# A change to a kernel

A Trainium2 kernel in raw Bass. Each change is traced through the code before it is run; then its result is given, and at the end why.

## The inputs

From the reference program:

~~~python
D_MODEL = 2048
BATCH = 1
SEQ = 512
DEPTH = 1
GLA_HEADS = 4
GLA_DK = D_MODEL // 16
GLA_DV = D_MODEL // 8
GLA_KEY_WIDTH = GLA_HEADS * GLA_DK
GLA_VAL_WIDTH = GLA_HEADS * GLA_DV
GLA_GATE_RANK = 16
GLA_TAU = 16.0
GLA_CHUNK = 64
CONV_WIDTH = D_MODEL // 2
CONV_KERNEL = 31
MIX_WIDTH = GLA_VAL_WIDTH + CONV_WIDTH
IN_WIDTH = 2 * GLA_KEY_WIDTH + 2 * GLA_VAL_WIDTH + GLA_GATE_RANK + 2 * CONV_WIDTH
SPLIT_Q = GLA_KEY_WIDTH
SPLIT_K = 2 * GLA_KEY_WIDTH
SPLIT_V = 2 * GLA_KEY_WIDTH + GLA_VAL_WIDTH
SPLIT_R = 2 * GLA_KEY_WIDTH + 2 * GLA_VAL_WIDTH
SPLIT_A = 2 * GLA_KEY_WIDTH + 2 * GLA_VAL_WIDTH + GLA_GATE_RANK
PEER_HEADS = 8
PEER_NKEYS = 128
PEER_EXPERTS = PEER_NKEYS * PEER_NKEYS
PEER_QDIM = 256
PEER_TOPK = 16
PEER_BLOCK = 128
LN_EPS = 1e-5
DEEPNORM_ALPHA = (2.0 * DEPTH) ** 0.25
DEEPNORM_BETA = (8.0 * DEPTH) ** -0.25
kernel_name = "hymba_gla_conformer_peer_deepnorm"
_drawn_inputs = setup_inputs
def setup_inputs(seed: int = 0) -> dict:
    key = jax.random.key(seed)
    ks = jax.random.split(key, 20)
    def nrm(k, shape, scale):
        return jax.random.normal(k, shape, jnp.float32) * scale
    return {
        "x": nrm(ks[0], (BATCH, SEQ, D_MODEL), 1.0),
        "w_in": nrm(ks[1], (DEPTH, D_MODEL, IN_WIDTH), D_MODEL ** -0.5),
        "w_a2": nrm(ks[2], (DEPTH, GLA_GATE_RANK, GLA_KEY_WIDTH), GLA_GATE_RANK ** -0.5),
        "b_a": nrm(ks[3], (DEPTH, GLA_KEY_WIDTH), 0.1),
        "gla_norm_g": 1.0 + nrm(ks[4], (DEPTH, GLA_VAL_WIDTH), 0.02),
        "conv_w": nrm(ks[5], (DEPTH, CONV_KERNEL, CONV_WIDTH), CONV_KERNEL ** -0.5),
        "conv_b": nrm(ks[6], (DEPTH, CONV_WIDTH), 0.02),
        "conv_ln_g": 1.0 + nrm(ks[7], (DEPTH, CONV_WIDTH), 0.02),
        "conv_ln_b": nrm(ks[8], (DEPTH, CONV_WIDTH), 0.02),
        "w_out": nrm(ks[9], (DEPTH, MIX_WIDTH, D_MODEL), DEEPNORM_BETA * MIX_WIDTH ** -0.5),
        "ln1_g": 1.0 + nrm(ks[10], (DEPTH, D_MODEL), 0.02),
        "ln1_b": nrm(ks[11], (DEPTH, D_MODEL), 0.02),
        "w_q": nrm(ks[12], (DEPTH, D_MODEL, PEER_HEADS * PEER_QDIM), D_MODEL ** -0.5),
        "sub_k1": nrm(ks[13], (DEPTH, PEER_HEADS, PEER_NKEYS, PEER_QDIM // 2), (PEER_QDIM // 2) ** -0.5),
        "sub_k2": nrm(ks[14], (DEPTH, PEER_HEADS, PEER_NKEYS, PEER_QDIM // 2), (PEER_QDIM // 2) ** -0.5),
        "u_tab": nrm(ks[15], (DEPTH, PEER_EXPERTS, D_MODEL), D_MODEL ** -0.5),
        "v_tab": nrm(ks[16], (DEPTH, PEER_EXPERTS, D_MODEL), DEEPNORM_BETA),
        "ln2_g": 1.0 + nrm(ks[17], (DEPTH, D_MODEL), 0.02),
        "ln2_b": nrm(ks[18], (DEPTH, D_MODEL), 0.02),
    }
def setup_inputs(seed=0):
    import zlib
    import numpy as np
    out = dict(_drawn_inputs(seed))
    spreads = {}
    factors = {'gla_norm_g': 3.402,
     'conv_ln_g': 2.992,
     'conv_ln_b': 3.311,
     'ln2_g': 2.824,
     'ln2_b': 2.842}
    for name, (base, spread) in spreads.items():
        noise = np.random.default_rng([zlib.crc32(name.encode()), seed]).standard_normal(out[name].shape)
        drawn = base * np.exp(spread * noise) if base else spread * noise
        out[name] = __import__('jax').numpy.asarray(drawn.astype(out[name].dtype))
    for name, factor in factors.items():
        out[name] = (out[name] * factor).astype(out[name].dtype)
    return out
~~~

## The kernel

This version passes the check below. Parts that the changes do not touch are left out, as marked.

~~~python
from contextlib import ExitStack
import numpy as np
import concourse.bass as bass
from concourse import mybir
from concourse.alu_op_type import AluOpType as ALU
F32 = mybir.dt.float32
F32R = mybir.dt.float32r
U32 = mybir.dt.uint32
I32 = mybir.dt.int32
ACT = mybir.ActivationFunctionType
AX = mybir.AxisListType
P = 128
T = 512
D = 2048
KT = D // P
TB = T // P
CHUNK = 1024
HALF = CHUNK // P
HEADS = 4
DV = 256
GC = 64
NGC = T // GC
TAPS = 31
CT = 8
PH = 8
NK = 128
TOPK = 16
NRAW = 4
NSPLIT = 2
GRP = 8
NGRP = NK // GRP
TILES_IN = 1 + 10 * HEADS
TILES_OUT = KT
TILES_Q = 2 * PH
C_IN = 2 * TILES_IN
C_OUT = 2 * TILES_OUT
C_Q = 2 * TILES_Q
C_HEAD = C_IN + C_OUT + C_Q
C_GRP = 4 * GRP
C_ALL = C_HEAD + NGRP * C_GRP
TG = 64
NTG = T // TG
EPS = 1e-5
ALPHA = 2.0 ** 0.25
TAU = 16.0
LOWEST = -3.0e38
def build(nc, stream, xT, w_a2, b_a, conv_w, vecs_conv, gla_g, ln_vecs, sub_k, out):
    es = ExitStack()
    with es:
        def sem(name):
            return es.enter_context(nc.semaphore(name))
        def sb(name, shape, dt=F32, ctx=es):
            return ctx.enter_context(nc.sbuf_tensor(name, shape, dt))
        xhi = sb("xhi", [P, KT, T], F32R)
        xlo = sb("xlo", [P, KT, T], F32R)
        raw = sb("raw", [P, NRAW, CHUNK])
        whi = sb("whi", [P, NSPLIT, CHUNK], F32R)
        wlo = sb("wlo", [P, NSPLIT, CHUNK], F32R)
        ident = sb("ident", [P, P])
        iota = sb("iota", [P, P])
        lnv = sb("lnv", [P, 4, KT])
        subk = sb("subk", [P, TILES_Q, NK])
        keyT = sb("keyT", [P, 3, T])
        mean_of = sb("mean_of", [P, 3, P])
        rstd = sb("rstd", [P, T])
        eps_col = sb("eps_col", [P, 1])
        front = ExitStack()
        def fb(name, shape, dt=F32):
            return sb(name, shape, dt, front)
# ... lines 70 to 100 left out
        lsq = sb("lsq", [P, 2, T], F32, mid)
        hful = sb("hful", [P, 2, T], F32, mid)
        mid.close()
        ret = ExitStack()
        def rb(name, shape, dt=F32):
            return sb(name, shape, dt, ret)
        score = rb("score", [P, TILES_Q, TB, NK])
# ... lines 108 to 117 left out
        best = rb("best", [P, TB, PH * TOPK])
        pick = rb("pick", [P, PH * TOPK, TOPK])
        keyf = rb("keyf", [P, 3, TB, PH * TOPK])
        gsum = rb("gsum", [P, TB * PH, 1])
        gexp = rb("gexp", [P, TB, PH * TOPK])
        ret.close()
        gat = ExitStack()
        gstage = sb("gstage", [P, 2, NK, TG], F32, gat)
        hotL = sb("hotL", [P, 2, 4, P], F32, gat)
        hotR = sb("hotR", [P, 2, 4, P], F32, gat)
        gat.close()
        pee = ExitStack()
        acc = sb("acc", [P, KT, T], F32, pee)
        shi = sb("shi", [P, GRP, T], F32R, pee)
        slo = sb("slo", [P, GRP, T], F32R, pee)
        gtile = sb("gtile", [P, 4, T], F32, pee)
        act_u = sb("act_u", [P, 2, T], F32, pee)
        s_f = sb("s_f", [P, 2, T], F32, pee)
        ysq = sb("ysq", [P, 2, T], F32, pee)
        pee.close()
        ps = es.enter_context(nc.psum_tensor("ps", [P, 8, T], F32))
        gates = nc.dram_tensor("gates", (NTG, P, NK, TG), F32, kind="Internal").ap()
        raw_landed = [sem(f"raw_landed{s}") for s in range(NRAW)]
        hi_made, lo_made = sem("hi_made"), sem("lo_made")
        split_begun = sem("split_begun")
        chunk_used = sem("chunk_used")
# ... lines 144 to 170 left out
        act_turn = sem("act_turn")
        sc_sub, sc_exp = sem("sc_sub"), sem("sc_exp")
        keys_made, keys_turned, keys_copied = sem("keys_made"), sem("keys_turned"), sem("keys_copied")
        hots_made, g_done, g_copied = sem("hots_made"), sem("g_done"), sem("g_copied")
        gstored = [sem("gstored0"), sem("gstored1")]
        g_landed = [sem(f"g_landed{i}") for i in range(4)]
        acc_ready = sem("acc_ready")
        u_act, s_prod, s_hi, s_lo = sem("u_act"), sem("s_prod"), sem("s_hi"), sem("s_lo")
        part_done, part_read = sem("part_done"), sem("part_read")
        y_sum, y_store, y_out = sem("y_sum"), sem("y_store"), sem("y_out")
        out_stored = sem("out_stored")
        BA, GG, CB, CG, CBB = 0, HEADS, 3 * HEADS, 3 * HEADS + CT, 3 * HEADS + 2 * CT
        HQ, HK, HV0, HV1, HG0, HC0, HG1, HC1, HR0, HR1 = range(10)
        def kv_of(n):
            return ps[:, 2 + 2 * (n % 2) + n // 4, (n // 2 % 2) * DV:(n // 2 % 2 + 1) * DV]
        def tile_of(h, which):
            return 1 + 10 * h + which
        block = es.enter_context(nc.Block())
        @block.sync
        def _(sp):
            for i in range(4):
                half = conv_out if i < 2 else gla_out
                sp.dma_start(half[:, 4 * (i % 2):4 * (i % 2) + 4, :], xT[:, 4 * i:4 * i + 4, :]).then_inc(x_landed[i], 16)
            for c in range(NRAW):
                sp.dma_start(raw[:, c, :], stream[c]).then_inc(raw_landed[c], 16)
            body = stream[NRAW:NRAW + (C_HEAD - NRAW) // NRAW * NRAW].rearrange("(i s) p f -> i s p f", s=NRAW)
            with sp.Fori(0, (C_HEAD - NRAW) // NRAW) as i:
                for s in range(NRAW):
                    sp.wait_ge(lo_made, NRAW * i + s + 1)
                    sp.dma_start(raw[:, s, :], body[i, s]).then_inc(raw_landed[s], 16)
            done = NRAW + (C_HEAD - NRAW) // NRAW * NRAW
            for c in range(done, C_HEAD):
                sp.wait_ge(lo_made, c - NRAW + 1)
                sp.dma_start(raw[:, c % NRAW, :], stream[c]).then_inc(raw_landed[c % NRAW], 16)
            table = stream[C_HEAD:C_ALL].rearrange("(g h s) p f -> g h s p f", g=NGRP, s=2 * NRAW)
            gview = gates.rearrange("n p (g i e) t -> g i e p n t", g=NGRP, e=4)
            def load(g, i, s, gates_too):
                slot = (C_HEAD + s) % NRAW
                sp.wait_ge(lo_made, C_GRP * g + 2 * NRAW * i + (C_HEAD - NRAW + s + 1))
                sp.dma_start(raw[:, slot, :], table[g, i, s]).then_inc(raw_landed[slot], 16)
                if gates_too and s % 2 == 0:
                    e = s // 2
                    sp.wait_ge(s_prod, GRP * g + 4 * i + (e + 1))
                    sp.dma_start(gtile[:, e, :].rearrange("p (n t) -> p n t", t=TG), gview[g, i, e]).then_inc(g_landed[e], 16)
            for half in range(2):
                sp.wait_ge(gstored[half], 16 * NTG // 2)
            with sp.Fori(0, NGRP) as g:
                with sp.Fori(0, GRP // 4) as i:
                    for s in range(2 * NRAW):
                        load(g, i, s, True)
                with sp.Fori(GRP // 4, GRP // 2) as i:
                    for s in range(2 * NRAW):
                        load(g, i, s, False)
            for i in range(4):
                sp.wait_ge(y_out, 4 * i + 4)
                sp.dma_start(out[:, 4 * i:4 * i + 4, :], acc[:, 4 * i:4 * i + 4, :]).then_inc(out_stored, 16)
            sp.wait_ge(out_stored, 64)
        @block.gpsimd
        def _(pool):
            pool.memset(ident[:, :], 0.0)
            pool.memset(causal[:, :, :], 1.0)
            pool.memset(reset[:, :], 1.0)
            pool.memset(eps_col[:, :], EPS)
            pool.memset(mean_of[:, 0, :], 1.0 / DV)
            pool.memset(mean_of[:, 1, :], 1.0 / (CT * P))
            pool.memset(mean_of[:, 2, :], 1.0 / D)
            pool.iota(iota[:, :], pattern=[[1, P]], base=0, channel_multiplier=0,
                      allow_small_or_imprecise_dtypes=True).then_inc(consts, 1)
            pool.wait_ge(consts, 1)
            pool.affine_select(out=ident[:, :], in_=ident[:, :], compare_op=ALU.not_equal, fill=1.0, base=0,
                               pattern=[[-1, P]], channel_multiplier=1)
            pool.memset(reset[:, :].rearrange("p (n c) -> p n c", c=GC)[:, :, 0:1], 0.0)
            pool.affine_select(out=causal[:, :, :], in_=causal[:, :, :], compare_op=ALU.is_ge, fill=0.0,
                               base=0, pattern=[[0, TB], [1, P]], channel_multiplier=-1).then_inc(consts, 1)
            pool.wait_ge(consts, 2)
            pool.memset(causal[0:GC, :, GC:P], 0.0).then_inc(consts, 1)
            pool.wait_ge(consts, 3)
            def split(slot, k, landed, c1):
                pool.wait_ge(chunk_used, c1)
                pool.wait_ge(raw_landed[slot], landed)
                pool.sem_inc(split_begun, 1)
                pool.tensor_scalar(whi[:, k, :], raw[:, slot, :], 1.0, 0.0, ALU.mult, ALU.add).then_inc(hi_made, 1)
                pool.wait_ge(hi_made, c1)
                pool.sem_inc(split_begun, 1)
                pool.tensor_tensor(wlo[:, k, :], raw[:, slot, :], whi[:, k, :].bitcast(F32),
                                   ALU.subtract).then_inc(lo_made, 1)
            total = C_ALL
            with pool.Fori(0, total // NRAW) as i:
                for s in range(NRAW):
                    split(s, s % NSPLIT, 16 * i + 16, NRAW * i + s + 1)
            for c in range(total // NRAW * NRAW, total):
                split(c % NRAW, c % NSPLIT, 16 * (c // NRAW + 1), c + 1)
        @block.tensor
        def _(pe):
            pe.sem_inc(chunk_used, NSPLIT)
            def tile(c0, bank, wait_x=None):
                for half in range(2):
                    pe.wait_ge(lo_made, c0 + half + 1)
                    for j in range(HALF):
                        k = half * HALF + j
                        if wait_x:
                            pe.wait_ge(wait_x, k + 1)
                        w, wl = whi[:, half, j * P:(j + 1) * P], wlo[:, half, j * P:(j + 1) * P]
                        pe.matmul(ps[:, bank, :], w, xhi[:, k, :], start=(k == 0), stop=False)
                        pe.matmul(ps[:, bank, :], w, xlo[:, k, :], start=False, stop=False)
                        last = pe.matmul(ps[:, bank, :], wl, xhi[:, k, :], start=False, stop=(k == KT - 1))
                        if j == HALF - 1 and half == 0:
                            last.then_inc(chunk_used, 1)
                last.then_inc(chunk_used, 1)
            def tile_n(n, wait_x=None):
                if n >= 2:
                    pe.wait_ge(bank_read[n % 2], n // 2)
                tile(2 * n, n % 2, wait_x)
            pe.wait_ge(consts, 3)
            pe.wait_ge(small_landed, 16 * 7)
# ... lines 286 to 341 left out
            def column_mean(src, n, which, bank, made, made0, done, used=None):
                for k in range(n):
                    pe.wait_ge(made, made0 + k + 1)
                    last = pe.matmul(ps[:, bank, :], mean_of[:, which, :], src(k), start=(k == 0), stop=(k == n - 1))
                    if used is not None and k < n - 1:
                        last.then_inc(used, 1)
                last.then_inc(done, 1)
# ... lines 349 to 362 left out
            def key_scores(m):
                pe.wait_ge(qk_copied, m + 1)
                if m >= 2:
                    pe.wait_ge(s_copied, m - 1)
                for b in range(TB):
                    last = pe.matmul(ps[:, 2 + m % 2, b * P:(b + 1) * P], qk[:, m % 2, b * P:(b + 1) * P],
                                     subk[:, m, :], start=True, stop=True)
                last.then_inc(s_done, 1)
            for m in range(TILES_Q):
                tile_n(TILES_IN + TILES_OUT + m, h_lo if m == 0 else None)
                if m >= 1:
                    key_scores(m - 1)
            key_scores(TILES_Q - 1)
            pe.wait_ge(keys_made, 1)
            for i in range(3):
                for b in range(TB):
                    last = pe.transpose(ps[:, 4 + i, b * P:(b + 1) * P], keyf[:, i, b, :], ident[:, :])
            last.then_inc(keys_turned, 1)
            pe.wait_ge(keys_copied, 1)
            pe.sem_inc(g_done, 2)
            with pe.Fori(0, T // 8) as i:
                for s in range(2):
                    pe.wait_ge(hots_made, 2 * i + (s + 1))
                    pe.wait_ge(g_copied, 2 * i + (s + 1))
                    for q in range(4):
                        last = pe.matmul(ps[:, 4 + s, q * P:(q + 1) * P], hotL[:, s, q, :], hotR[:, s, q, :],
                                         start=True, stop=True)
                    last.then_inc(g_done, 1)
            with pe.Fori(0, NGRP) as g:
                with pe.Fori(0, GRP // 2) as i:
                    for e in range(2):
                        pe.wait_ge(u_act, GRP * g + 2 * i + (e + 1))
                        tile(C_GRP * g + 4 * i + (C_HEAD + 2 * e), e)
                with pe.Fori(0, GRP // 2) as i:
                    for j in range(2):
                        pe.wait_ge(part_read, GRP * g + 2 * i + (j + 1))
                        for q in range(2):
                            pe.wait_ge(lo_made, C_GRP * g + 4 * i + (C_HEAD + 2 * GRP + 2 * j + q + 1))
                            for ee in range(4):
                                e = 4 * q + ee
                                pe.wait_ge(s_lo, GRP * g + (e + 1))
                                for d in range(2):
                                    cols = slice((2 * ee + d) * P, (2 * ee + d + 1) * P)
                                    o = ps[:, 2 + 2 * j + d, :]
                                    pe.matmul(o, whi[:, q, cols], shi[:, e, :], start=(e == 0), stop=False)
                                    pe.matmul(o, whi[:, q, cols], slo[:, e, :], start=False, stop=False)
                                    last = pe.matmul(o, wlo[:, q, cols], shi[:, e, :], start=False, stop=(e == GRP - 1))
                            last.then_inc(chunk_used, 1)
            pe.wait_ge(y_sum, 1)
            for k in range(KT):
                last = pe.matmul(ps[:, 6, :], mean_of[:, 2, :], acc[:, k, :], start=(k == 0), stop=(k == KT - 1))
# ... lines 414 to 419 left out
        def _(act):
            steps = [0]
            def step(ins):
                steps[0] += 1
                ins.then_inc(act_step, 1)
                act.wait_ge(act_step, steps[0])
# ... lines 426 to 433 left out
            def evacuate(n, out_ap, func=ACT.Copy, **kw):
                act.wait_ge(chunk_used, NSPLIT + 2 * n + 2)
                return act.activation(out_ap, ps[:, n % 2, :], func, **kw)
# ... lines 437 to 444 left out
                def n_of(w):
                    return tile_of(h, w)
# ... lines 447 to 518 left out
            for k in range(KT):
# ... lines 520 to 523 left out
                act.wait_ge(h_full, k + 1)
                act.activation(xhi[:, k, :], hful[:, k % 2, :], ACT.Copy).then_inc(h_hi, 1)
            def copy_scores(m):
                act.wait_ge(s_done, m + 1)
                act.activation(score[:, m, :, :], ps[:, 2 + m % 2, :].rearrange("p (b k) -> p b k", k=NK),
                               ACT.Copy).then_inc(s_copied, 1)
            for m in range(TILES_Q):
                n = TILES_IN + TILES_OUT + m
# ... lines 532 to 540 left out
            copy_scores(TILES_Q - 1)
            act.wait_ge(sc_sub, 1)
            act.activation(gexp[:, :, :], best[:, :, :], ACT.Exp).then_inc(sc_exp, 1)
            act.wait_ge(keys_turned, 1)
            act.activation(keyT[:, :, :], ps[:, 4:7, :], ACT.Copy).then_inc(keys_copied, 1)
            act.wait_ge(keys_copied, 1)
            act.sem_inc(g_copied, 2)
            def gate_stage(n, half):
                with act.Fori(0, TG // 8) as i:
                    for s in range(2):
                        act.wait_ge(g_done, 2 * i + TG // 4 * n + (s + 3))
                        act.sem_inc(act_turn, 1)
                        act.activation(gstage[:, half, :, :].rearrange("p k (i s q) -> p k i s q", s=2, q=4)[:, :, i, s, :],
                                       ps[:, 4 + s, :].rearrange("p (q k) -> p k q", q=4), ACT.Copy).then_inc(g_copied, 1)
            for n in range(NTG):
                half = n % 2
                if n >= 2:
                    act.wait_ge(gstored[half], 16 * (n // 2))
                gate_stage(n, half)
                act.wait_ge(g_copied, TG // 4 * (n + 1) + 2)
                act.dma_start(gates[n], gstage[:, half, :, :]).then_inc(gstored[half], 16)
            for half in range(2):
                act.wait_ge(gstored[half], 16 * NTG // 2)
            act.wait_ge(acc_ready, 1)
            act.sem_inc(u_act, 2)
            with act.Fori(0, NGRP) as g:
                for e in range(GRP):
                    act.wait_ge(chunk_used, C_GRP * g + (NSPLIT + C_HEAD + 2 * e + 2))
                    act.wait_ge(s_prod, GRP * g + (e + 3))
                    act.sem_inc(act_turn, 1)
                    act.activation(act_u[:, e % 2, :], ps[:, e % 2, :], ACT.Gelu).then_inc(u_act, 1)
                    act.wait_ge(s_prod, GRP * g + (e + 5))
                    act.sem_inc(act_turn, 1)
                    act.activation(shi[:, e, :], s_f[:, e % 2, :], ACT.Copy).then_inc(s_hi, 1)
            for k in range(KT):
                act.wait_ge(centred, HEADS + CT + KT + k + 1)
                if k >= 2:
                    act.wait_ge(v_turned, HEADS + CT + KT + k - 1)
                act.activation(ysq[:, k % 2, :], acc[:, k, :], ACT.Square).then_inc(squared, 1)
            act.wait_ge(v_turned, HEADS + CT + 2 * KT)
            act.activation(rstd[:, :], ps[:, 7, :], ACT.Sqrt, bias=eps_col[:, 0:1]).then_inc(rooted, 1)
            for k in range(KT):
                act.wait_ge(y_sum, k + 2)
                act.activation(acc[:, k, :], acc[:, k, :], ACT.Identity, bias=lnv[:, 3, k:k + 1]).then_inc(y_out, 1)
        @block.vector
        def _(dve):
            steps = [0]
            def step(ins):
                steps[0] += 1
                ins.then_inc(dve_step, 1)
                dve.wait_ge(dve_step, steps[0])
# ... lines 592 to 600 left out
            def chunks(a):
                return a.rearrange("p (n c) -> p n c", c=GC)
# ... lines 603 to 614 left out
                def n_of(w):
                    return tile_of(h, w)
# ... lines 617 to 635 left out
                def gated(j, w):
                    dve.wait_ge(chunk_used, NSPLIT + 2 * n_of(w) + 2)
                    dve.wait_ge(bank_read[n_of(w - 1) % 2], n_of(w - 1) // 2 + 1)
                    dve.tensor_tensor(cpad[:, j, TAPS - 1:], ps[:, n_of(w) % 2, :], sg[:, :],
                                      ALU.mult).then_inc(bank_read[n_of(w) % 2], 1)
                    dve.wait_ge(bank_read[n_of(w) % 2], n_of(w) // 2 + 1)
                    dve.sem_inc(c_ready, 1)
# ... lines 643 to 674 left out
            def centre(buf, k, done0, count):
                dve.tensor_tensor(buf[:, k, :], buf[:, k, :], ps[:, 2, :], ALU.subtract).then_inc(centred, 1)
# ... lines 677 to 709 left out
            for k in range(KT):
                dve.wait_ge(h_hi, k + 1)
                dve.tensor_tensor(xlo[:, k, :], hful[:, k % 2, :], xhi[:, k, :].bitcast(F32),
                                  ALU.subtract).then_inc(h_lo, 1)
            def top16(src, spare, vals, idx):
                step(dve.max(vals[:, 0:8], src))
                dve.max_index(idx[:, 0:8], vals[:, 0:8], src)
                step(dve.match_replace(spare, vals[:, 0:8], src, LOWEST))
                step(dve.max(vals[:, 8:16], spare))
                step(dve.max_index(idx[:, 8:16], vals[:, 8:16], spare))
# ... lines 720 to 730 left out
                                           topv[:, b, m, :].unsqueeze(1).to_broadcast([P, TOPK, TOPK]), ALU.add))
                    r = slice(h * TOPK, (h + 1) * TOPK)
                    top16(cand[:, :], cut2[:, :], best[:, b, r], posi[:, b, r])
            step(dve.tensor_copy(topf[:, :, :, :], topi[:, :, :, :]))
            for half in range(2):
                if half == 0:
                    step(dve.tensor_single_scalar(posx[:, :, :], posi[:, :, :], 4, ALU.logical_shift_right))
# ... lines 738 to 744 left out
                    keys = topf[:, b, :, :].rearrange("p (h two) j -> p h two j", two=2)[:, :, half, :]
                    step(dve.tensor_tensor(p4, p4, keys.unsqueeze(2).to_broadcast([P, PH, TOPK, TOPK]), ALU.mult))
                    step(dve.tensor_reduce(keyf[:, half, b, :], pick[:, :, :], AX.X, ALU.add))
            b3 = best[:, :, :].rearrange("p b (h k) -> p (b h) k", k=TOPK)
            step(dve.tensor_copy(gsum[:, :, :], b3[:, :, 0:1]))
            dve.tensor_tensor(b3, b3, gsum[:, :, :].to_broadcast([P, TB * PH, TOPK]), ALU.subtract).then_inc(sc_sub, 1)
            dve.wait_ge(sc_exp, 1)
            e3 = gexp[:, :, :].rearrange("p b (h k) -> p (b h) k", k=TOPK)
            step(dve.tensor_reduce(gsum[:, :, 0], e3, AX.X, ALU.add))
            step(dve.reciprocal(gsum[:, :, 0], gsum[:, :, 0]))
            dve.tensor_tensor(keyf[:, 2, :, :].rearrange("p b (h k) -> p (b h) k", k=TOPK), e3,
                              gsum[:, :, :].to_broadcast([P, TB * PH, TOPK]), ALU.mult).then_inc(keys_made, 1)
            dve.wait_ge(keys_copied, 1)
            kv4 = keyT[:, :, :].rearrange("p c (i s q) -> p c i s q", s=2, q=4)
            with dve.Fori(0, T // 8) as i:
                for s in range(2):
                    dve.wait_ge(g_done, 2 * i + (s + 1))
                    for q in range(4):
                        dve.tensor_scalar(hotL[:, s, q, :], iota[:, :], kv4[:, 0, i, s, q:q + 1],
                                          kv4[:, 2, i, s, q:q + 1], ALU.is_equal, ALU.mult)
                        last = dve.tensor_scalar(hotR[:, s, q, :], iota[:, :], kv4[:, 1, i, s, q:q + 1], None, ALU.is_equal)
                    last.then_inc(hots_made, 1)
            for half in range(2):
                dve.wait_ge(gstored[half], 16 * NTG // 2)
            for k in range(KT):
                dve.tensor_scalar(acc[:, k, :], xhi[:, k, :].bitcast(F32), ALPHA, None, ALU.mult)
            last = None
            for k in range(KT):
                if k == 0:
                    step(dve.memset(act_u[:, :, :], 0.0))
                last = dve.scalar_tensor_tensor(out=acc[:, k, :], in0=xlo[:, k, :].bitcast(F32), scalar=ALPHA,
                                                in1=acc[:, k, :], op0=ALU.mult, op1=ALU.add)
            last.then_inc(acc_ready, 1)
            dve.wait_ge(acc_ready, 1)
            dve.sem_inc(s_prod, 4)
            dve.sem_inc(part_read, 2)
            with dve.Fori(0, NGRP) as g:
                for e in range(GRP):
                    dve.wait_ge(u_act, GRP * g + (e + 3))
                    dve.wait_ge(g_landed[e % 4], 32 * g + 16 * (e // 4 + 1))
                    dve.tensor_tensor(s_f[:, e % 2, :], act_u[:, e % 2, :], gtile[:, e % 4, :], ALU.mult).then_inc(s_prod, 1)
                    dve.wait_ge(s_hi, GRP * g + (e + 1))
                    dve.tensor_tensor(slo[:, e, :], s_f[:, e % 2, :], shi[:, e, :].bitcast(F32), ALU.subtract).then_inc(s_lo, 1)
                for j in range(GRP):
                    dve.wait_ge(chunk_used, C_GRP * g + (NSPLIT + C_HEAD + 2 * GRP + 2 * j + 2))
                    dve.tensor_tensor(acc[:, 2 * j:2 * j + 2, :], acc[:, 2 * j:2 * j + 2, :],
                                      ps[:, 2 + 2 * (j % 2):4 + 2 * (j % 2), :], ALU.add).then_inc(part_read, 1)
            dve.wait_ge(part_read, NGRP * GRP + 2)
            dve.sem_inc(y_sum, 1)
            dve.wait_ge(mean_done, HEADS + 3)
            for k in range(KT):
                dve.tensor_tensor(acc[:, k, :], acc[:, k, :], ps[:, 6, :], ALU.subtract).then_inc(centred, 1)
            dve.wait_ge(rooted, HEADS + 3)
            step(dve.reciprocal(rstd[:, :], rstd[:, :]))
            for k in range(KT):
                dve.wait_ge(squared, HEADS + CT + KT + k + 1)
                dve.scalar_tensor_tensor(out=acc[:, k, :], in0=acc[:, k, :], scalar=lnv[:, 2, k:k + 1],
                                         in1=rstd[:, :], op0=ALU.mult, op1=ALU.mult).then_inc(y_sum, 1)
def pack(w):
    m = w.shape[1] // P
    return w.reshape(2, HALF, P, m, P).transpose(3, 0, 2, 1, 4).reshape(2 * m, P, CHUNK)
def pack_tables(u, v):
    u = u.reshape(NK, NGRP, GRP, 2, HALF, P).transpose(1, 2, 3, 5, 4, 0).reshape(NGRP, 2 * GRP, P, CHUNK)
    v = v.reshape(NK, NGRP, 2, 4, KT // 2, 2 * P).transpose(1, 4, 2, 0, 3, 5).reshape(NGRP, KT, P, CHUNK)
    return np.concatenate([u, v], axis=1).reshape(NGRP * C_GRP, P, CHUNK)
def columns(v):
    return v.reshape(-1, P).T
def mixer_order(w_in):
    q, k, v, r, a, c_val, c_gate = np.split(w_in, [512, 1024, 2048, 3072, 3088, 4112], axis=1)
    tiles = [a, np.zeros((D, P - a.shape[1]), w_in.dtype)]
    for h in range(HEADS):
        tiles += [q[:, h * P:(h + 1) * P], k[:, h * P:(h + 1) * P], v[:, h * DV:(h + 1) * DV]]
        for m in (2 * h, 2 * h + 1):
            tiles += [c_gate[:, m * P:(m + 1) * P], c_val[:, m * P:(m + 1) * P]]
        tiles.append(r[:, h * DV:(h + 1) * DV])
    return np.concatenate(tiles, axis=1)
def kernel(x, w_in, w_a2, b_a, gla_norm_g, conv_w, conv_b, conv_ln_g, conv_ln_b, w_out,
# ... lines 822 to 842 left out
    args = [nc.dram_tensor(k, v.shape, mybir.dt.from_np(v.dtype), kind="ExternalInput").ap()
            for k, v in data.items()]
    out = nc.dram_tensor("out", (P, KT, T), F32, kind="ExternalOutput").ap()
# ... lines 846 to 850 left out
~~~

## The check

Each version is built for the chip and then run in the instruction-level simulator with its race detector on. The run must end, and the outputs must be finite and agree with the reference within bounds. A version can fail by a data race, a semaphore race, a deadlock, NaN or inf, wrong values, a read of memory that it has not written, or a refusal by the build. The simulator fills memory that was never written with NaN and refuses most reads of bytes that still belong to an earlier tile.

## Change 1, to the kernel above

~~~diff
--- before.py
+++ after.py
@@ -37,9 +37,17 @@
 C_Q = 2 * TILES_Q
 C_HEAD = C_IN + C_OUT + C_Q
 C_GRP = 4 * GRP
-C_ALL = C_HEAD + NGRP * C_GRP
 TG = 64
 NTG = T // TG
+QB = 4
+BATCHES = (3, 3, 2, 3, 3, 2)
+EARLY_FREE = 8
+EARLY = EARLY_FREE + NTG * len(BATCHES) // 2
+EGRP = EARLY // GRP
+C_EARLY = C_HEAD
+C_LATE = C_EARLY + 2 * EARLY
+C_MAIN = C_LATE + EGRP * 2 * GRP
+C_ALL = C_MAIN + (NGRP - EGRP) * C_GRP
 EPS = 1e-5
 ALPHA = 2.0 ** 0.25
 TAU = 16.0
@@ -60,7 +68,6 @@
         iota = sb("iota", [P, P])
         lnv = sb("lnv", [P, 4, KT])
         subk = sb("subk", [P, TILES_Q, NK])
-        keyT = sb("keyT", [P, 3, T])
         mean_of = sb("mean_of", [P, 3, P])
         rstd = sb("rstd", [P, T])
         eps_col = sb("eps_col", [P, 1])
@@ -101,6 +108,8 @@
         lsq = sb("lsq", [P, 2, T], F32, mid)
         hful = sb("hful", [P, 2, T], F32, mid)
         mid.close()
+        act_u = sb("act_u", [P, 2, T])
+        keyT = sb("keyT", [P, 3, T])
         ret = ExitStack()
         def rb(name, shape, dt=F32):
             return sb(name, shape, dt, ret)
@@ -123,20 +132,21 @@
         ret.close()
         gat = ExitStack()
         gstage = sb("gstage", [P, 2, NK, TG], F32, gat)
-        hotL = sb("hotL", [P, 2, 4, P], F32, gat)
-        hotR = sb("hotR", [P, 2, 4, P], F32, gat)
+        hotL = sb("hotL", [P, 4, QB, P], F32, gat)
+        hotR = sb("hotR", [P, 4, QB, P], F32, gat)
         gat.close()
         pee = ExitStack()
         acc = sb("acc", [P, KT, T], F32, pee)
         shi = sb("shi", [P, GRP, T], F32R, pee)
         slo = sb("slo", [P, GRP, T], F32R, pee)
         gtile = sb("gtile", [P, 4, T], F32, pee)
-        act_u = sb("act_u", [P, 2, T], F32, pee)
+        atile = sb("atile", [P, 4, T], F32, pee)
         s_f = sb("s_f", [P, 2, T], F32, pee)
         ysq = sb("ysq", [P, 2, T], F32, pee)
         pee.close()
         ps = es.enter_context(nc.psum_tensor("ps", [P, 8, T], F32))
         gates = nc.dram_tensor("gates", (NTG, P, NK, TG), F32, kind="Internal").ap()
+        early_acts = nc.dram_tensor("early_acts", (EARLY, P, T), F32, kind="Internal").ap()
         raw_landed = [sem(f"raw_landed{s}") for s in range(NRAW)]
         hi_made, lo_made = sem("hi_made"), sem("lo_made")
         split_begun = sem("split_begun")
@@ -174,6 +184,8 @@
         hots_made, g_done, g_copied = sem("hots_made"), sem("g_done"), sem("g_copied")
         gstored = [sem("gstored0"), sem("gstored1")]
         g_landed = [sem(f"g_landed{i}") for i in range(4)]
+        a_landed = [sem(f"a_landed{i}") for i in range(4)]
+        acts_stored = [sem("acts_stored0"), sem("acts_stored1")]
         acc_ready = sem("acc_ready")
         u_act, s_prod, s_hi, s_lo = sem("u_act"), sem("s_prod"), sem("s_hi"), sem("s_lo")
         part_done, part_read = sem("part_done"), sem("part_read")
@@ -202,25 +214,41 @@
             for c in range(done, C_HEAD):
                 sp.wait_ge(lo_made, c - NRAW + 1)
                 sp.dma_start(raw[:, c % NRAW, :], stream[c]).then_inc(raw_landed[c % NRAW], 16)
-            table = stream[C_HEAD:C_ALL].rearrange("(g h s) p f -> g h s p f", g=NGRP, s=2 * NRAW)
             gview = gates.rearrange("n p (g i e) t -> g i e p n t", g=NGRP, e=4)
-            def load(g, i, s, gates_too):
+            aview = early_acts.rearrange("(g i e) p t -> g i e p t", i=GRP // 4, e=4)
+            def load(src, c, s):
                 slot = (C_HEAD + s) % NRAW
-                sp.wait_ge(lo_made, C_GRP * g + 2 * NRAW * i + (C_HEAD - NRAW + s + 1))
-                sp.dma_start(raw[:, slot, :], table[g, i, s]).then_inc(raw_landed[slot], 16)
-                if gates_too and s % 2 == 0:
-                    e = s // 2
-                    sp.wait_ge(s_prod, GRP * g + 4 * i + (e + 1))
-                    sp.dma_start(gtile[:, e, :].rearrange("p (n t) -> p n t", t=TG), gview[g, i, e]).then_inc(g_landed[e], 16)
+                sp.wait_ge(lo_made, c - (NRAW - 1))
+                sp.dma_start(raw[:, slot, :], src).then_inc(raw_landed[slot], 16)
+            def load_gates(g, i, e):
+                sp.wait_ge(s_prod, GRP * g + 4 * i + (e + 1))
+                sp.dma_start(gtile[:, e, :].rearrange("p (n t) -> p n t", t=TG), gview[g, i, e]).then_inc(g_landed[e], 16)
+            early = stream[C_EARLY:C_LATE].rearrange("(i s) p f -> i s p f", s=NRAW)
+            with sp.Fori(0, 2 * EARLY // NRAW) as i:
+                for s in range(NRAW):
+                    load(early[i, s], NRAW * i + (C_EARLY + s), s)
             for half in range(2):
                 sp.wait_ge(gstored[half], 16 * NTG // 2)
-            with sp.Fori(0, NGRP) as g:
+                sp.wait_ge(acts_stored[half], 16 * EARLY // 2)
+            late = stream[C_LATE:C_MAIN].rearrange("(g h s) p f -> g h s p f", g=EGRP, s=2 * NRAW)
+            with sp.Fori(0, EGRP) as g:
+                with sp.Fori(0, GRP // 4) as i:
+                    for e in range(4):
+                        load_gates(g, i, e)
+                        sp.dma_start(atile[:, e, :], aview[g, i, e]).then_inc(a_landed[e], 16)
                 with sp.Fori(0, GRP // 4) as i:
                     for s in range(2 * NRAW):
-                        load(g, i, s, True)
+                        load(late[g, i, s], 2 * GRP * g + 2 * NRAW * i + (C_LATE + s), s)
+            main = stream[C_MAIN:C_ALL].rearrange("(g h s) p f -> g h s p f", g=NGRP - EGRP, s=2 * NRAW)
+            with sp.Fori(0, NGRP - EGRP) as g:
+                with sp.Fori(0, GRP // 4) as i:
+                    for s in range(2 * NRAW):
+                        load(main[g, i, s], C_GRP * g + 2 * NRAW * i + (C_MAIN + s), s)
+                        if s % 2 == 0:
+                            load_gates(g + EGRP, i, s // 2)
                 with sp.Fori(GRP // 4, GRP // 2) as i:
                     for s in range(2 * NRAW):
-                        load(g, i, s, False)
+                        load(main[g, i, s], C_GRP * g + 2 * NRAW * i + (C_MAIN + s), s)
             for i in range(4):
                 sp.wait_ge(y_out, 4 * i + 4)
                 sp.dma_start(out[:, 4 * i:4 * i + 4, :], acc[:, 4 * i:4 * i + 4, :]).then_inc(out_stored, 16)
@@ -263,8 +291,10 @@
         @block.tensor
         def _(pe):
             pe.sem_inc(chunk_used, NSPLIT)
-            def tile(c0, bank, wait_x=None):
+            def tile(c0, bank, wait_x=None, between=None):
                 for half in range(2):
+                    if between and half == 1:
+                        between()
                     pe.wait_ge(lo_made, c0 + half + 1)
                     for j in range(HALF):
                         k = half * HALF + j
@@ -373,41 +403,63 @@
                 if m >= 1:
                     key_scores(m - 1)
             key_scores(TILES_Q - 1)
+            with pe.Fori(0, EARLY_FREE // 2) as i:
+                for e in range(2):
+                    pe.wait_ge(u_act, 2 * i + (e + 1))
+                    tile(4 * i + (C_EARLY + 2 * e), e)
             pe.wait_ge(keys_made, 1)
             for i in range(3):
                 for b in range(TB):
                     last = pe.transpose(ps[:, 4 + i, b * P:(b + 1) * P], keyf[:, i, b, :], ident[:, :])
             last.then_inc(keys_turned, 1)
             pe.wait_ge(keys_copied, 1)
-            pe.sem_inc(g_done, 2)
-            with pe.Fori(0, T // 8) as i:
-                for s in range(2):
-                    pe.wait_ge(hots_made, 2 * i + (s + 1))
-                    pe.wait_ge(g_copied, 2 * i + (s + 1))
-                    for q in range(4):
-                        last = pe.matmul(ps[:, 4 + s, q * P:(q + 1) * P], hotL[:, s, q, :], hotR[:, s, q, :],
-                                         start=True, stop=True)
-                    last.then_inc(g_done, 1)
-            with pe.Fori(0, NGRP) as g:
+            pe.sem_inc(g_done, 4)
+            per = TG // QB
+            et = len(BATCHES) // 2
+            with pe.Fori(0, NTG // 2) as i:
+                made = [0]
+                def batches(n):
+                    for _ in range(n):
+                        s = made[0] % 4
+                        pe.wait_ge(hots_made, 2 * per * i + (made[0] + 1))
+                        pe.wait_ge(g_copied, 2 * per * i + (made[0] + 1))
+                        for q in range(QB):
+                            last = pe.matmul(ps[:, 4 + s, q * P:(q + 1) * P], hotL[:, s, q, :], hotR[:, s, q, :],
+                                             start=True, stop=True)
+                        last.then_inc(g_done, 1)
+                        made[0] += 1
+                for e in range(2 * et):
+                    pe.wait_ge(u_act, 2 * et * i + (EARLY_FREE + e + 1))
+                    tile(4 * et * i + (C_EARLY + 2 * EARLY_FREE + 2 * e), e % 2,
+                         between=lambda: batches(BATCHES[2 * e % len(BATCHES)]))
+                    batches(BATCHES[(2 * e + 1) % len(BATCHES)])
+            def v_part(p0, c0, s0, j):
+                pe.wait_ge(part_read, p0 + 1)
+                for q in range(2):
+                    pe.wait_ge(lo_made, c0 + (q + 1))
+                    for ee in range(4):
+                        e = 4 * q + ee
+                        pe.wait_ge(s_lo, s0 + (e + 1))
+                        for d in range(2):
+                            cols = slice((2 * ee + d) * P, (2 * ee + d + 1) * P)
+                            o = ps[:, 2 + 2 * j + d, :]
+                            pe.matmul(o, whi[:, q, cols], shi[:, e, :], start=(e == 0), stop=False)
+                            pe.matmul(o, whi[:, q, cols], slo[:, e, :], start=False, stop=False)
+                            last = pe.matmul(o, wlo[:, q, cols], shi[:, e, :], start=False, stop=(e == GRP - 1))
+                    last.then_inc(chunk_used, 1)
+            with pe.Fori(0, EGRP) as g:
+                with pe.Fori(0, GRP // 2) as i:
+                    for j in range(2):
+                        v_part(GRP * g + 2 * i + j, 2 * GRP * g + 4 * i + (C_LATE + 2 * j), GRP * g, j)
+            with pe.Fori(EGRP, NGRP) as g:
                 with pe.Fori(0, GRP // 2) as i:
                     for e in range(2):
                         pe.wait_ge(u_act, GRP * g + 2 * i + (e + 1))
-                        tile(C_GRP * g + 4 * i + (C_HEAD + 2 * e), e)
+                        tile(C_GRP * g + 4 * i + (C_MAIN - EGRP * C_GRP + 2 * e), e)
                 with pe.Fori(0, GRP // 2) as i:
                     for j in range(2):
-                        pe.wait_ge(part_read, GRP * g + 2 * i + (j + 1))
-                        for q in range(2):
-                            pe.wait_ge(lo_made, C_GRP * g + 4 * i + (C_HEAD + 2 * GRP + 2 * j + q + 1))
-                            for ee in range(4):
-                                e = 4 * q + ee
-                                pe.wait_ge(s_lo, GRP * g + (e + 1))
-                                for d in range(2):
-                                    cols = slice((2 * ee + d) * P, (2 * ee + d + 1) * P)
-                                    o = ps[:, 2 + 2 * j + d, :]
-                                    pe.matmul(o, whi[:, q, cols], shi[:, e, :], start=(e == 0), stop=False)
-                                    pe.matmul(o, whi[:, q, cols], slo[:, e, :], start=False, stop=False)
-                                    last = pe.matmul(o, wlo[:, q, cols], shi[:, e, :], start=False, stop=(e == GRP - 1))
-                            last.then_inc(chunk_used, 1)
+                        v_part(GRP * g + 2 * i + j, C_GRP * g + 4 * i + (C_MAIN - EGRP * C_GRP + 2 * GRP + 2 * j),
+                               GRP * g, j)
             pe.wait_ge(y_sum, 1)
             for k in range(KT):
                 last = pe.matmul(ps[:, 6, :], mean_of[:, 2, :], acc[:, k, :], start=(k == 0), stop=(k == KT - 1))
@@ -541,31 +593,69 @@
             copy_scores(TILES_Q - 1)
             act.wait_ge(sc_sub, 1)
             act.activation(gexp[:, :, :], best[:, :, :], ACT.Exp).then_inc(sc_exp, 1)
+            act.sem_inc(u_act, 2)
+            def early_gelu(t, turn, e):
+                act.wait_ge(chunk_used, 2 * t + (NSPLIT + C_EARLY + 2))
+                if turn is not None:
+                    act.wait_ge(acts_stored[e], turn)
+                act.sem_inc(act_turn, 1)
+                act.activation(act_u[:, e, :], ps[:, e, :], ACT.Gelu).then_inc(u_act, 1)
+                act.wait_ge(u_act, t + 3)
+                act.sem_inc(act_turn, 1)
+            for t in range(2):
+                early_gelu(t, None, t)
+                act.dma_start(early_acts[t], act_u[:, t, :]).then_inc(acts_stored[t], 16)
+            first = early_acts[0:EARLY_FREE].rearrange("(i e) p t -> i e p t", e=2)
+            with act.Fori(1, EARLY_FREE // 2) as i:
+                for e in range(2):
+                    early_gelu(2 * i + e, 16 * i, e)
+                    act.dma_start(first[i, e], act_u[:, e, :]).then_inc(acts_stored[e], 16)
             act.wait_ge(keys_turned, 1)
             act.activation(keyT[:, :, :], ps[:, 4:7, :], ACT.Copy).then_inc(keys_copied, 1)
             act.wait_ge(keys_copied, 1)
-            act.sem_inc(g_copied, 2)
-            def gate_stage(n, half):
-                with act.Fori(0, TG // 8) as i:
-                    for s in range(2):
-                        act.wait_ge(g_done, 2 * i + TG // 4 * n + (s + 3))
+            act.sem_inc(g_copied, 4)
+            per = TG // QB
+            et = len(BATCHES) // 2
+            rest = early_acts[EARLY_FREE:EARLY].rearrange("(i e) p t -> i e p t", e=2 * et)
+            blocks = gates.rearrange("(i half) p k t -> i half p k t", half=2)
+            def gate_stages(i, first_turn):
+                made = [0]
+                def batches(n):
+                    for _ in range(n):
+                        b = made[0]
+                        half, q0 = b // per, b % per * QB
+                        if b % per == 0 and not first_turn:
+                            act.wait_ge(gstored[half], 16 * i)
+                        act.wait_ge(g_done, 2 * per * i + (b + 5))
                         act.sem_inc(act_turn, 1)
-                        act.activation(gstage[:, half, :, :].rearrange("p k (i s q) -> p k i s q", s=2, q=4)[:, :, i, s, :],
-                                       ps[:, 4 + s, :].rearrange("p (q k) -> p k q", q=4), ACT.Copy).then_inc(g_copied, 1)
-            for n in range(NTG):
-                half = n % 2
-                if n >= 2:
-                    act.wait_ge(gstored[half], 16 * (n // 2))
-                gate_stage(n, half)
-                act.wait_ge(g_copied, TG // 4 * (n + 1) + 2)
-                act.dma_start(gates[n], gstage[:, half, :, :]).then_inc(gstored[half], 16)
+                        act.activation(gstage[:, half, :, q0:q0 + QB], ps[:, 4 + b % 4, :].rearrange("p (q k) -> p k q", q=QB),
+                                       ACT.Copy).then_inc(g_copied, 1)
+                        made[0] += 1
+                        if made[0] % per == 0:
+                            act.wait_ge(g_copied, 2 * per * i + (made[0] + 4))
+                            act.dma_start(blocks[i, half], gstage[:, half, :, :]).then_inc(gstored[half], 16)
+                for e in range(2 * et):
+                    batches(BATCHES[2 * e % len(BATCHES)])
+                    early_gelu(2 * et * i + (EARLY_FREE + e), 16 * et * i + 16 * (EARLY_FREE // 2 + e // 2), e % 2)
+                    act.dma_start(rest[i, e], act_u[:, e % 2, :]).then_inc(acts_stored[e % 2], 16)
+                    batches(BATCHES[(2 * e + 1) % len(BATCHES)])
+            gate_stages(0, True)
+            with act.Fori(1, NTG // 2) as i:
+                gate_stages(i, False)
             for half in range(2):
                 act.wait_ge(gstored[half], 16 * NTG // 2)
+                act.wait_ge(acts_stored[half], 16 * EARLY // 2)
             act.wait_ge(acc_ready, 1)
-            act.sem_inc(u_act, 2)
-            with act.Fori(0, NGRP) as g:
+            with act.Fori(0, EGRP) as g:
                 for e in range(GRP):
-                    act.wait_ge(chunk_used, C_GRP * g + (NSPLIT + C_HEAD + 2 * e + 2))
+                    if e == 0:
+                        act.wait_ge(chunk_used, 2 * GRP * g + (NSPLIT + C_LATE))
+                    act.wait_ge(s_prod, GRP * g + (e + 5))
+                    act.sem_inc(act_turn, 1)
+                    act.activation(shi[:, e, :], s_f[:, e % 2, :], ACT.Copy).then_inc(s_hi, 1)
+            with act.Fori(EGRP, NGRP) as g:
+                for e in range(GRP):
+                    act.wait_ge(chunk_used, C_GRP * g + (NSPLIT + C_MAIN - EGRP * C_GRP + 2 * e + 2))
                     act.wait_ge(s_prod, GRP * g + (e + 3))
                     act.sem_inc(act_turn, 1)
                     act.activation(act_u[:, e % 2, :], ps[:, e % 2, :], ACT.Gelu).then_inc(u_act, 1)
@@ -731,6 +821,9 @@
                                            topv[:, b, m, :].unsqueeze(1).to_broadcast([P, TOPK, TOPK]), ALU.add))
                     r = slice(h * TOPK, (h + 1) * TOPK)
                     top16(cand[:, :], cut2[:, :], best[:, b, r], posi[:, b, r])
+            b3 = best[:, :, :].rearrange("p b (h k) -> p (b h) k", k=TOPK)
+            step(dve.tensor_copy(gsum[:, :, :], b3[:, :, 0:1]))
+            dve.tensor_tensor(b3, b3, gsum[:, :, :].to_broadcast([P, TB * PH, TOPK]), ALU.subtract).then_inc(sc_sub, 1)
             step(dve.tensor_copy(topf[:, :, :, :], topi[:, :, :, :]))
             for half in range(2):
                 if half == 0:
@@ -745,9 +838,6 @@
                     keys = topf[:, b, :, :].rearrange("p (h two) j -> p h two j", two=2)[:, :, half, :]
                     step(dve.tensor_tensor(p4, p4, keys.unsqueeze(2).to_broadcast([P, PH, TOPK, TOPK]), ALU.mult))
                     step(dve.tensor_reduce(keyf[:, half, b, :], pick[:, :, :], AX.X, ALU.add))
-            b3 = best[:, :, :].rearrange("p b (h k) -> p (b h) k", k=TOPK)
-            step(dve.tensor_copy(gsum[:, :, :], b3[:, :, 0:1]))
-            dve.tensor_tensor(b3, b3, gsum[:, :, :].to_broadcast([P, TB * PH, TOPK]), ALU.subtract).then_inc(sc_sub, 1)
             dve.wait_ge(sc_exp, 1)
             e3 = gexp[:, :, :].rearrange("p b (h k) -> p (b h) k", k=TOPK)
             step(dve.tensor_reduce(gsum[:, :, 0], e3, AX.X, ALU.add))
@@ -755,11 +845,11 @@
             dve.tensor_tensor(keyf[:, 2, :, :].rearrange("p b (h k) -> p (b h) k", k=TOPK), e3,
                               gsum[:, :, :].to_broadcast([P, TB * PH, TOPK]), ALU.mult).then_inc(keys_made, 1)
             dve.wait_ge(keys_copied, 1)
-            kv4 = keyT[:, :, :].rearrange("p c (i s q) -> p c i s q", s=2, q=4)
-            with dve.Fori(0, T // 8) as i:
-                for s in range(2):
-                    dve.wait_ge(g_done, 2 * i + (s + 1))
-                    for q in range(4):
+            kv4 = keyT[:, :, :].rearrange("p c (i s q) -> p c i s q", s=4, q=QB)
+            with dve.Fori(0, T // (4 * QB)) as i:
+                for s in range(4):
+                    dve.wait_ge(g_done, 4 * i + (s + 1))
+                    for q in range(QB):
                         dve.tensor_scalar(hotL[:, s, q, :], iota[:, :], kv4[:, 0, i, s, q:q + 1],
                                           kv4[:, 2, i, s, q:q + 1], ALU.is_equal, ALU.mult)
                         last = dve.tensor_scalar(hotR[:, s, q, :], iota[:, :], kv4[:, 1, i, s, q:q + 1], None, ALU.is_equal)
@@ -767,28 +857,36 @@
             for half in range(2):
                 dve.wait_ge(gstored[half], 16 * NTG // 2)
             for k in range(KT):
-                dve.tensor_scalar(acc[:, k, :], xhi[:, k, :].bitcast(F32), ALPHA, None, ALU.mult)
-            last = None
-            for k in range(KT):
-                if k == 0:
-                    step(dve.memset(act_u[:, :, :], 0.0))
+                last = dve.tensor_scalar(acc[:, k, :], xhi[:, k, :].bitcast(F32), ALPHA, None, ALU.mult)
+            step(last)
+            for k in range(KT):
                 last = dve.scalar_tensor_tensor(out=acc[:, k, :], in0=xlo[:, k, :].bitcast(F32), scalar=ALPHA,
                                                 in1=acc[:, k, :], op0=ALU.mult, op1=ALU.add)
             last.then_inc(acc_ready, 1)
             dve.wait_ge(acc_ready, 1)
             dve.sem_inc(s_prod, 4)
             dve.sem_inc(part_read, 2)
-            with dve.Fori(0, NGRP) as g:
+            def multiply(g, e, src):
+                dve.tensor_tensor(s_f[:, e % 2, :], src, gtile[:, e % 4, :], ALU.mult).then_inc(s_prod, 1)
+                dve.wait_ge(s_hi, GRP * g + (e + 1))
+                dve.tensor_tensor(slo[:, e, :], s_f[:, e % 2, :], shi[:, e, :].bitcast(F32), ALU.subtract).then_inc(s_lo, 1)
+            def add_parts(c0):
+                for j in range(GRP):
+                    dve.wait_ge(chunk_used, c0 + (2 * j + 2))
+                    dve.tensor_tensor(acc[:, 2 * j:2 * j + 2, :], acc[:, 2 * j:2 * j + 2, :],
+                                      ps[:, 2 + 2 * (j % 2):4 + 2 * (j % 2), :], ALU.add).then_inc(part_read, 1)
+            with dve.Fori(0, EGRP) as g:
+                for e in range(GRP):
+                    dve.wait_ge(a_landed[e % 4], 32 * g + 16 * (e // 4 + 1))
+                    dve.wait_ge(g_landed[e % 4], 32 * g + 16 * (e // 4 + 1))
+                    multiply(g, e, atile[:, e % 4, :])
+                add_parts(2 * GRP * g + (NSPLIT + C_LATE))
+            with dve.Fori(EGRP, NGRP) as g:
                 for e in range(GRP):
                     dve.wait_ge(u_act, GRP * g + (e + 3))
                     dve.wait_ge(g_landed[e % 4], 32 * g + 16 * (e // 4 + 1))
-                    dve.tensor_tensor(s_f[:, e % 2, :], act_u[:, e % 2, :], gtile[:, e % 4, :], ALU.mult).then_inc(s_prod, 1)
-                    dve.wait_ge(s_hi, GRP * g + (e + 1))
-                    dve.tensor_tensor(slo[:, e, :], s_f[:, e % 2, :], shi[:, e, :].bitcast(F32), ALU.subtract).then_inc(s_lo, 1)
-                for j in range(GRP):
-                    dve.wait_ge(chunk_used, C_GRP * g + (NSPLIT + C_HEAD + 2 * GRP + 2 * j + 2))
-                    dve.tensor_tensor(acc[:, 2 * j:2 * j + 2, :], acc[:, 2 * j:2 * j + 2, :],
-                                      ps[:, 2 + 2 * (j % 2):4 + 2 * (j % 2), :], ALU.add).then_inc(part_read, 1)
+                    multiply(g, e, act_u[:, e % 2, :])
+                add_parts(C_GRP * g + (NSPLIT + C_MAIN - EGRP * C_GRP + 2 * GRP))
             dve.wait_ge(part_read, NGRP * GRP + 2)
             dve.sem_inc(y_sum, 1)
             dve.wait_ge(mean_done, HEADS + 3)
@@ -806,7 +904,8 @@
 def pack_tables(u, v):
     u = u.reshape(NK, NGRP, GRP, 2, HALF, P).transpose(1, 2, 3, 5, 4, 0).reshape(NGRP, 2 * GRP, P, CHUNK)
     v = v.reshape(NK, NGRP, 2, 4, KT // 2, 2 * P).transpose(1, 4, 2, 0, 3, 5).reshape(NGRP, KT, P, CHUNK)
-    return np.concatenate([u, v], axis=1).reshape(NGRP * C_GRP, P, CHUNK)
+    parts = [u[:EGRP], v[:EGRP], np.concatenate([u[EGRP:], v[EGRP:]], axis=1)]
+    return np.concatenate([p.reshape(-1, P, CHUNK) for p in parts])
 def columns(v):
     return v.reshape(-1, P).T
 def mixer_order(w_in):
~~~

### Trace

**Step 1. Hunks in order.**
- Constants: QB=4, BATCHES sums to 16, EARLY=8+8·3=32, EGRP=4. C_HEAD=82+32+32=146, C_LATE=210, C_MAIN=274, C_ALL=274+12·32=658.
- SBUF: `keyT` moves after `mid.close()`; `act_u` becomes persistent; `hotL`/`hotR` get 4 slots; `atile` is new; DRAM `early_acts` is new.
- Semaphores: `a_landed` ×4, `acts_stored` ×2.
- sync: early, late and main chunk loads, with gate and activation loads.
- PE: early tiles (banks 0, 1), gate batches (banks 4 to 7) between tile halves, `v_part` (banks 2 to 5).
- ACT: early Gelu and store, interleaved gate copies, a late loop with only `shi`.
- DVE: softmax subtraction earlier, four hot slots, no `act_u` memset, `multiply`/`add_parts`.
- `pack_tables`: new order.

**Step 2. Space.** Does the `pee` stack fit? Persistent bytes: 32768·2+16384+8192·2+512·2+256+8192+1536+2048+32 (eps padded) = 111392. `act_u` ends at 115488, `keyT` at 121632. `pee` is 32768+16384·2+8192·2+4096·2=90112, which ends at 211744. The Trainium skill's SBUF page gives about 208 KiB usable, so about 1,100 bytes are spare. `gat` ends at 121632+65536+16384=203552. Lines 70 to 100 and 108 to 117 are left out; no persistent buffer is seen there, which leaves a small doubt.

**Step 3. Stream order.** The old C_ALL was 146+512=658, so the size agrees. `pack_tables` gives 4·16=64 u chunks (146 to 209), 64 v chunks (210 to 273), then 12 groups of 32. The bases are even, so `whi[:, half]` matches `s % NSPLIT`. 146, 210 and 274 are all 2 mod 4, so `slot = (C_HEAD + s) % NRAW` is the chunk's slot. `sp.wait_ge(lo_made, c - (NRAW - 1))` for chunk c means chunk c-4 is split, and the raw slot is free.

**Step 4. Softmax moved.** `sc_sub` follows the top16 calls, each of whose writes to `best` is under `step`. ACT reads `best` after `sc_sub`; DVE rewrites `gsum` only after `sc_exp`. Index work uses `posi` and `topf`. Lines 738 to 744 are partly left out.

**Step 5. Early tiles 0 to 7.** ACT adds 2 to `u_act`. Tile t waits `u_act` ≥ t+1: tile 0 needs 1; tile 2 needs 3, reached by Gelu 0; tile 7 needs 8, reached by Gelu 5. Gelu t waits `chunk_used` ≥ 2t+150; after tile 0 it is 2+148=150. The DMA follows `act.wait_ge(u_act, t + 3)`, the completion of that Gelu. Reuse of slot e at i=1 waits `acts_stored[e]` ≥ 16, one complete store; at i=3, 48. Could bank 0 or 1 still be under evacuation for tile 0? `key_scores` waited `qk_copied` for every m, so no.

**Step 6. `act_u` over mid and front bytes.** Its first write needs chunk 147 used, hence PE past `h_lo`, which the first Q tile waits on. DVE's `hful` reads are thereby complete. `act_u` and `keyT` lie below `ret`, `gat` and `pee`, so neither is overlaid later.

**Step 7. Gate batches.** `g_done` starts at 4. DVE for batch b waits b+1, meaning PE finished b-4; PE waits `hots_made` ≥ b+1 and `g_copied` ≥ b+1, meaning copy b-4 is done (4 were added). Batch 0 finds 4; batch 4 needs 5; batch 127 needs 128. ACT waits 32i+b+5, the completion of this batch. Banks 4 to 6 held `keyT`'s source, and the `g_copied` seed follows `act.wait_ge(keys_copied, 1)`. Bank 7 was last used in the GLA heads, long before.
Tokens: DVE slot (i,s,q) is 16i+4s+q = 4b+q. ACT writes `q0 = b % per * QB`, per=16, into half b//16. Shapes [P,128,4] agree on both sides.
Stores: made=16 waits `g_copied` ≥ 32i+20, and `blocks[i, half]` is gates[2i+half]. Reuse at i=1 waits `gstored` ≥ 16; at i=3, 48.

**Step 8. Does interleaving deadlock?** Per e, PE does half 0, A batches, half 1, B batches; ACT does A copies, Gelu, store, B copies. Pairs are (3,3),(2,3),(3,2) twice: 32 batches per i. PE never needs a copy or a Gelu of work that it has yet to issue: tile t wants Gelu t-2, batch b wants copy b-4. Tile chunks are 12i+162+2e; i=3, e=5 gives 208, the last early tile. The lambda is called inside `tile` while `e` is current. The open group lies in bank 0 or 1 and the batches in 4 to 7, so a `start` clears no bits of the group; the skill's PSUM page limits the clearing to the written bank. The store count for tile 8+6i+e is 3i+4+e//2, matching 48i+16(4+e//2). SP has loaded chunks 146 to 209 before it blocks on `gstored` and `acts_stored` (64 and 256), so the tiles do not starve.

**Step 9. Late groups.** SP at g=0 loads gate and act for e=0..3 after `s_prod` ≥ 1..4 (the seed of 4 comes after `acc_ready`); the second four need 5 to 8, products 0 to 3. Product 0 needs `a_landed` and `g_landed` at 16, and its `slo` then needs `s_hi`, which ACT gives after `chunk_used` ≥ 212 and `s_prod` ≥ 5. No V chunk is needed, so no cycle forms. Then SP loads 16 V chunks and PE runs. At g=1 ACT's first `shi` write waits 228, all V chunks of group 0 used; DVE's `slo` write follows `add_parts`, which waited the same 228. Is `atile` guarded? Its DMA follows `load_gates` for the same slot, whose `s_prod` wait means that the product which last read both tiles is complete.
`atile` occupies `hotR`'s bytes, 195360 to 203552. `s_prod` descends from `gstored`, thus from every `g_copied` and `g_done`, so PE's reads are over. `early_acts` reads come after both `acts_stored` waits.

**Step 10. V parts.** `part_read` ≥ p0+1 with seed 2 means part p0-2 is read. The seed descends from `acc_ready`, so ACT's reads of banks 4 and 5 are over. DVE waits 16g+212+2j+2: 214, up to 228 at j=7; g=3 ends at 276.

**Step 11. Main groups.** PE at g=4: 128+146=274, right; V at 290. `u_act` stands at 34; tile 32 needs 33. ACT waits `chunk_used` ≥ 278 and `s_prod` ≥ 35, Gelu makes 35, and DVE waits 35. `act_u` is free of stores by ACT's `acts_stored` wait of 256. `g_landed` continues at 32g, with SP passing `g + EGRP`. The last group, g=15, uses V chunks 642 to 657, the end of the stream. The total of `part_read` is 130, as waited.

**Step 12. Dropped memset.** Does anything depend on it? Every `act_u` slot is written whole by a Gelu before its read. `step(last)` orders the two `acc` passes: it waits for the sixteenth write on an in-order engine, and the second pass reads after that. `acc` begins after both `gstored` waits of 64.

**Step 13. Weighing.** All counts agree on first, middle and last trips. The remaining doubts are the margin of about 1,100 bytes and the unseen allocations. The riskiest new access is the `atile` load over `hotR` and over its own earlier slot, closed by `sp.wait_ge(s_prod, GRP * g + 4 * i + (e + 1))`. The forecast is that the version passes.

Verdict before the run: it passes the check (chance of passing: 84 in 100).

### Result

The version passed the check.

## Why change 1 passed

A near version deadlocked:

~~~text
DeadlockException: Deadlock detected!
simulate(): machine quiescent with 17 timeline(s) still parked — deadlock:
  Core 0: PL waits for PE, PE waits for DVE, DVE waits for SP, SP waits for PL.
  The program has branches, so an instruction said to be still to come may never run.
  Core 0: PL is stuck at I-579 (EventSemaphore, just before kernel.py:280): chunk_used (Sem107) is 213 and must be >= 214. PE I-5633 (Matmult, kernel.py:448) adds 1 on each pass of its loop, and PE is stuck in that loop at I-5640; 11 more instructions would add to it.
[cut]
~~~

From that version to this one:

~~~diff
--- before.py
+++ after.py
@@ -234,8 +234,8 @@
             with sp.Fori(0, EGRP) as g:
                 with sp.Fori(0, GRP // 4) as i:
-                    for s in range(2 * NRAW):
-                        if s % 2 == 0:
-                            load_gates(g, i, s // 2)
-                            sp.dma_start(atile[:, s // 2, :], aview[g, i, s // 2]).then_inc(a_landed[s // 2], 16)
+                    for e in range(4):
+                        load_gates(g, i, e)
+                        sp.dma_start(atile[:, e, :], aview[g, i, e]).then_inc(a_landed[e], 16)
+                with sp.Fori(0, GRP // 4) as i:
                     for s in range(2 * NRAW):
                         load(late[g, i, s], 2 * GRP * g + 2 * NRAW * i + (C_LATE + s), s)
~~~

The delicate place is the SP queue in the first late group. PE needs all eight `slo` tiles for one output part: `pe.wait_ge(s_lo, s0 + (e + 1))` with e = 4 to 7 guards the second V chunk, 211. Those products need gates and stored activations for e = 4 to 7. Here SP issues all eight pairs through `load_gates(g, i, e)` and the `atile` load before any V chunk. Their highest wait, `s_prod` ≥ 8, needs only the seed of 4 and products 0 to 3.

The near version put four pairs ahead of eight V chunks in each turn of `i`, so the second four came behind the first eight V chunks. Chunk 217 (s = 7, i = 0) needs `lo_made` ≥ 214, so chunk 213 must be split. That split waits `chunk_used` ≥ 214, which is chunk 211 used. The message shows 213: only chunk 210 was used. PE likely waits for `s_lo` of e = 4, DVE for that tile's load, and SP for `lo_made` before it reaches i = 1. This matches "PL waits for PE, PE waits for DVE, DVE waits for SP, SP waits for PL".

The main groups still interleave, but with U chunks, whose tiles wait for `u_act` and not for `s_lo`.

On a chip. No chip run of this version is shown, and a pass in the simulator leaves that open.

The trace in hindsight. Step 9 decided it: "No V chunk is needed, so no cycle forms. Then SP loads 16 V chunks". Recounted, the second four gate waits are 5 to 8 against a seed of 4, and ACT's first `shi` copy needs `chunk_used` ≥ 212, which the 210 earlier chunks plus 2 give. Step 13 ranked the overwrite of `atile` as the riskiest access; the near run shows that the load order in the same hunk was the place that broke. Step 2 (about 1,100 bytes spare, lines left out) and step 4 (index work partly left out) rested on unprinted lines; the pass settles both for the build and the simulator.

To carry over. When one in-order DMA queue feeds both the weight ring and the operands of the same accumulation, count how many ring chunks can be loaded before the consumer needs its last operand, and check that this operand's load is issued before the queue blocks on the ring.
